# A change to a kernel

A Trainium2 kernel in Tile for eight cores. Each change is traced through the code before it is run; then its result is given, and at the end why.

## The inputs

From the reference program:

~~~python
D_MODEL = 1024
BATCH = 1
SEQ = 1024
DEPTH = 1
SSD_HEADS = 16
SSD_HEAD_DIM = 64
SSD_INNER = SSD_HEADS * SSD_HEAD_DIM
SSD_GROUPS = 2
SSD_STATE = 128
SSD_BC = SSD_GROUPS * SSD_STATE
SSD_CONV = 4
SSD_CONV_DIM = SSD_INNER + 2 * SSD_BC
SSD_CHUNK = 128
DT_MIN = 0.001
DT_MAX = 0.1
ATT_HEADS = 16
ATT_KV_HEADS = 4
ATT_HEAD_DIM = 64
ATT_INNER = ATT_HEADS * ATT_HEAD_DIM
IDX_HEADS = 8
IDX_DIM = 64
TOPK_MAX = 256
Q_BLOCK = 128
MIX_WIDTH = SSD_INNER + ATT_INNER
IN_SPLITS = (SSD_INNER, SSD_CONV_DIM, SSD_HEADS,
             ATT_INNER, ATT_KV_HEADS * ATT_HEAD_DIM, ATT_KV_HEADS * ATT_HEAD_DIM,
             IDX_HEADS * IDX_DIM, IDX_DIM, IDX_HEADS)
D_IN_PROJ = sum(IN_SPLITS)
D_FF = 2816
FFN_CONV = 3
LN_EPS = 1e-5
RMS_EPS = 1e-5
DEEPNORM_ALPHA = (2 * DEPTH) ** 0.25
DEEPNORM_BETA = (8 * DEPTH) ** -0.25
kernel_name = "hymba_ssd_dsa_convffn_deepnorm"
_first_inputs = setup_float32
_narrow_inputs = setup_float32
~~~

The reference program's inputs, by name, type and shape, before any split over the cores:

~~~text
x: bfloat16 [1, 1024, 1024]
w_in: bfloat16 [1, 1024, 4696]
ssd_conv_w: bfloat16 [1, 4, 1536]
ssd_conv_b: bfloat16 [1, 1536]
dt_bias: bfloat16 [1, 16]
a_log: bfloat16 [1, 16]
d_skip: bfloat16 [1, 16]
ssd_norm_g: bfloat16 [1, 1024]
idx_k_norm_g: bfloat16 [1, 64]
idx_k_norm_b: bfloat16 [1, 64]
w_out: bfloat16 [1, 2048, 1024]
ln1_g: bfloat16 [1, 1024]
ln1_b: bfloat16 [1, 1024]
ffn_w_up: bfloat16 [1, 1024, 5632]
ffn_conv_w: bfloat16 [1, 3, 5632]
ffn_conv_b: bfloat16 [1, 5632]
ffn_w_down: bfloat16 [1, 2816, 1024]
ln2_g: bfloat16 [1, 1024]
ln2_b: bfloat16 [1, 1024]
~~~

## The kernel

This version passes the check below.

~~~python
import concourse.bass as bass
from concourse import mybir
from concourse.masks import make_identity
BF = mybir.dt.bfloat16
F32 = mybir.dt.float32
I8 = mybir.dt.int8
I16 = mybir.dt.int16
I32 = mybir.dt.int32
ALU = mybir.AluOpType
ACTF = mybir.ActivationFunctionType
AX = mybir.AxisListType
RG = [list(range(8))]
ALPHA = 2.0 ** 0.25
NEG = -1.0e30
INVIS = -1.875
INVIS_KEY = -0x3FF0
SC_SCALE = 2.0 ** -60
TOPK = 256
MASK8 = -128.0
DMA_DEPTH = 3
def input_shard_spec():
    return {"x": (None, ("core_a", "core_b", "hbm"), None)}
def kernel(tc, ins, outs):
    nc = tc.nc
    V, S, G, PE, SP = nc.vector, nc.scalar, nc.gpsimd, nc.tensor, nc.sync
    out = outs[0]
    x = ins["x"]
    w_in = ins["w_in"][0]
    w_out = ins["w_out"][0]
    w_up = ins["ffn_w_up"][0]
    w_dn = ins["ffn_w_down"][0]
    import contextlib
    es = contextlib.ExitStack()
    with es:
        const = es.enter_context(tc.sbuf_pool(name="const", bufs=1))
        wpool = es.enter_context(tc.sbuf_pool(name="w", bufs=1))
        work = es.enter_context(tc.sbuf_pool(name="work", bufs=1))
        two = es.enter_context(tc.sbuf_pool(name="two", bufs=2))
        psA = es.enter_context(tc.psum_pool(name="psA", bufs=2))
        psB = es.enter_context(tc.psum_pool(name="psB", bufs=2))
        def ps1(shape, dt=F32, tag="ps1"):
            return psA.tile(shape, dt, name=tag, tag=tag)
        def ps2(shape, dt=F32):
            return psB.tile(shape, dt, name="ps2", tag="ps2")
        def wslot(name="wslot"):
            return wpool.tile([128, 8192], BF, name=name, tag="wslot", bufs=8)
        def f4(name):
            return work.tile([128, 1024], F32, name=name, tag="f4", bufs=3)
        def b2(name, dt=BF):
            return work.tile([128, 1024], dt, name=name, tag="b2", bufs=5)
        class Carve:
            def __init__(self, t):
                self.t, self.o = t, 0
            def take(self, n):
                v = self.t[:, self.o:self.o + n]
                self.o += n
                assert self.o <= 8192
                return v
        ident = const.tile([128, 128], BF, name="ident")
        make_identity(nc, ident[:])
        iot = f4("iot")
        G.iota(iot[:], [[1, 1024]], base=0, channel_multiplier=-1, allow_small_or_imprecise_dtypes=True)
        def sync_after(i, trig):
            tc.add_manual_dep(
                i.ins, trig.ins.name,
                mybir.DependencyInfo(mybir.DependencyClass.Sync, mybir.DependencyReason.DATA),
                reason="bandwidth",
            )
        def order(i, prev):
            tc.add_manual_dep(
                i.ins, prev.ins.name,
                mybir.DependencyInfo(mybir.DependencyClass.NoSync, mybir.DependencyReason.DATA),
                reason="order",
            )
        wq_hist = []
        def wload(dst, src):
            i = SP.dma_start(out=dst, in_=src)
            if wq_hist:
                order(i, wq_hist[-1])
            if len(wq_hist) >= DMA_DEPTH:
                sync_after(i, wq_hist[-DMA_DEPTH])
            wq_hist.append(i)
            return i
        def kview(c0, n):
            return w_in[:, c0:c0 + n].rearrange("(k p) c -> p k c", p=128)
        wA = wslot("wA")[:].rearrange("p (k c) -> p k c", c=1024)
        xTall = wslot("xTall")[:].rearrange("p (r f) -> p r f", f=1024)
        wsm = Carve(wslot("wsm"))
        wKW = wsm.take(8 * 72).rearrange("p (k c) -> p k c", c=72)
        wDT = wsm.take(8 * 16).rearrange("p (k c) -> p k c", c=16)
        wBC = wsm.take(8 * 512).rearrange("p (k c) -> p k c", c=512)
        xr = const.tile([128, 1024], BF, name="xr")
        wload(xr[:], x[0])
        wload(wKW, kview(4624, 72))
        wload(wDT, kview(2560, 16))
        SP.dma_start(out=wA[:, :, 512:1024], in_=kview(4112, 512))
        wload(wBC[:, 0:4, :], kview(2048, 512)[:, 0:4, :])
        pid = SP.partition_id()
        pr1 = const.tile([60, 128], BF, name="pr1")
        pr4 = const.tile([24, 128], BF, name="pr4")
        pr2 = const.tile([88, 128], BF, name="pr2")
        pr3 = const.tile([88, 128], BF, name="pr3")
        hb = const.tile([128, 4, 64], BF, name="hb")
        S.dma_start(out=hb[:, 1, :], in_=ins["idx_k_norm_g"][0].partition_broadcast(128))
        S.dma_start(out=hb[:, 2, :], in_=ins["idx_k_norm_b"][0].partition_broadcast(128))
        nhalf = const.tile([128, 1], F32, name="nhalf")
        V.memset(nhalf[:], -0.5)
        warm = work.tile([128, 1], F32, name="warm")
        def preload(func, prevs):
            i = S.activation(warm[:], nhalf[:], func)
            for p in prevs:
                order(i, p)
            return i
        i_pre = preload(ACTF.Exp, [])
        order(S.dma_start(out=pr1[0:48, :], in_=ins["ssd_conv_w"][0].rearrange("j (t p) -> (j t) p", p=128)), i_pre)
        S.dma_start(out=pr1[48:60, :], in_=ins["ssd_conv_b"][0].rearrange("(t p) -> t p", p=128))
        S.dma_start(out=hb[:, 0, 0:16], in_=ins["dt_bias"][0].partition_broadcast(128))
        S.dma_start(out=hb[:, 0, 16:32], in_=ins["a_log"][0].partition_broadcast(128))
        S.dma_start(out=hb[:, 0, 32:48], in_=ins["d_skip"][0].partition_broadcast(128))
        ones1 = const.tile([1, 128], F32, name="ones1")
        V.memset(ones1[:], 1.0)
        onesm = const.tile([128, 128], BF, name="onesm")
        V.memset(onesm[:], 1.0)
        onesf = const.tile([128, 128], F32, name="onesf")
        V.memset(onesf[:], 1.0)
        pidi = const.tile([1, 1], I32, name="pidi")
        vpid = V.partition_id()
        V.store(pidi[:], vpid)
        pidf1 = const.tile([1, 1], F32, name="pidf1")
        V.tensor_copy(pidf1[:], pidi[:])
        p_pid = ps1([128, 1])
        PE.matmul(p_pid[:], ones1[:], pidf1[:], start=True, stop=True)
        pidf = const.tile([128, 1], F32, name="pidf")
        V.tensor_copy(pidf[:], p_pid[:])
        first = const.tile([128, 1], F32, name="first")
        V.tensor_scalar(out=first[:], in0=pidf[:], scalar1=0.5, scalar2=None, op0=ALU.is_ge)
        t128 = const.tile([128, 1], F32, name="t128")
        V.tensor_scalar(out=t128[:], in0=pidf[:], scalar1=128.0, scalar2=None, op0=ALU.mult)
        def rstd(dst, var_ap, scale, eps):
            tmp = work.tile([128, dst.shape[1]], F32, name="rstmp", tag="rstmp%d" % dst.shape[1])
            V.tensor_scalar(out=tmp[:], in0=var_ap, scalar1=scale, scalar2=eps, op0=ALU.mult, op1=ALU.add)
            G.tensor_tensor(out=dst, in0=tmp[:], in1=nhalf[:].to_broadcast([128, dst.shape[1]]), op=ALU.pow)
        def tcols(src, n, name, chained=False):
            p = ps1([128, n], BF)
            i_t = PE.transpose(p[:], src[0:n, :], ident[0:n, 0:n])
            if chained:
                chain(i_t)
            t = const.tile([128, n], F32, name=name)
            S.copy(t[:], p[:])
            return t
        xT = work.tile([128, 1040], BF, name="xT", tag="xt")[:, 0:1024]
        def keep_warm0(n, prev=None):
            p = ps1([128, 512], tag="px")
            for _ in range(n):
                i = PE.matmul(p[:], ident[:], ident[:].unsqueeze(1).to_broadcast([128, 4, 128]), start=True, stop=True)
                if prev is not None:
                    order(i, prev)
            return i
        p_x = ps1([128, 8, 128], BF)
        for k in range(8):
            i_x = PE.transpose(p_x[:, k, :], xr[:, k * 128:(k + 1) * 128], ident[:])
        V.tensor_copy(xT[:, 0:512], p_x[:, 0:4, :].rearrange("p a b -> p (a b)"))
        V.tensor_copy(xT[:, 512:1024], p_x[:, 4:8, :].rearrange("p a b -> p (a b)"))
        def xk(k):
            return xT[:, k * 128:(k + 1) * 128]
        ssd1 = Carve(wslot("ssd1"))
        ssd2 = Carve(wslot("ssd2"))
        LTf = ssd1.take(2048)
        Exf = ssd1.take(2048)
        LT = LTf.rearrange("p (c l) -> p c l", l=128)
        Ex = Exf.rearrange("p (a l) -> p a l", a=2)
        Cpf = ssd1.take(2048)
        Cp = Cpf.rearrange("p (a l) -> p a l", a=2)
        xdt = ssd1.take(1024)
        xw = ssd1.take(1024)
        pre = ssd2.take(1028)
        brow = ssd2.take(1024)
        xrow = ssd2.take(1024)
        incl = ssd2.take(1024).rearrange("p (a d c) -> p a d c", a=2, c=8)
        xTh = ssd2.take(8 * 131).rearrange("p (k f) -> p k f", f=131)
        bco = ssd2.take(4 * 131).rearrange("p (t f) -> p t f", f=131)
        cmask = brow
        cbT = ssd2.take(1024).rearrange("p (c l) -> p c l", l=128)
        G.tensor_copy(xTh[:, :, 3:131], xT.rearrange("p (k f) -> p k f", f=128))
        def allgather(dst, src):
            with tc.collective(replica_groups=RG, shared_outs=[dst], sems=1) as cc:
                (recv,) = cc.sems
                inc = cc.remote_dma_broadcast_einops(dst, src, remote_sem=recv, repeat="R p f -> S p R f")
                cc.wait_inc(recv, inc, acquire=[dst])
                return cc.last_trigger
        def alltoall(dst, src):
            with tc.collective(replica_groups=RG, shared_outs=[dst], sems=1) as cc:
                (recv,) = cc.sems
                inc = cc.remote_dma_broadcast_einops(dst, src, remote_sem=recv, rearrange="R p S f -> S p R f")
                trig = cc.last_trigger
                cc.wait_inc(recv, inc, acquire=[dst])
                return trig
        def exchange(pairs):
            with tc.collective(replica_groups=RG, shared_outs=[d for d, _ in pairs], sems=len(pairs)) as cc:
                incs = [cc.remote_dma_broadcast_einops(d, a, remote_sem=sm, rearrange="R p S f -> S p R f") for (d, a), sm in zip(pairs, cc.sems)]
                for (d, _), n, sm in zip(pairs, incs, cc.sems):
                    cc.wait_inc(sm, n, acquire=[d])
        p_ki = ps1([128, 72])
        for k in range(8):
            i_kim = PE.matmul(p_ki[:], xk(k), wKW[:, k, :], start=(k == 0), stop=(k == 7))
        wi = const.tile([128, 8], F32, name="wi")
        V.tensor_copy(wi[:], p_ki[:, 64:72])
        st = work.tile([128, 6], F32, name="st")
        mv = work.tile([128, 2], F32, name="mv")
        V.bn_stats(st[:], p_ki[:, 0:64])
        V.bn_aggr(mv[:], st[:])
        dsend = const.tile([128, 8, 4], BF, name="dsend")
        drecv = const.tile([128, 8, 4], BF, name="drecv")
        p_dt = ps1([128, 8, 2])
        for k in range(8):
            i_dt = PE.matmul(p_dt[:].rearrange("p s a -> p (s a)"), xk(k), wDT[:, k, :], start=(k == 0), stop=(k == 7))
        i_w = keep_warm0(4, i_dt)
        rki = work.tile([128, 1], F32, name="rki")
        rstd(rki[:], mv[:, 1:2], 1.0, 1e-5)
        V.tensor_copy(dsend[:, :, 0:2], p_dt[:])
        V.tensor_tensor(out=dsend[:, :, 2:4], in0=p_dt[:], in1=dsend[:, :, 0:2], op=ALU.subtract)
        kin = work.tile([128, 64], F32, name="kin")
        V.tensor_scalar(out=kin[:], in0=p_ki[:, 0:64], scalar1=mv[:, 0:1], scalar2=rki[:], op0=ALU.subtract, op1=ALU.mult)
        V.tensor_tensor(out=kin[:], in0=kin[:], in1=hb[:, 1, :], op=ALU.mult)
        ki2 = work.tile([128, 2, 64], BF, name="ki2")
        V.tensor_tensor(out=ki2[:], in0=kin[:].unsqueeze(1).to_broadcast([128, 2, 64]),
                        in1=hb[:, 2, :].unsqueeze(1).to_broadcast([128, 2, 64]), op=ALU.add)
        p_kt = ps1([128, 128], BF)
        i_kt = PE.transpose(p_kt[:], ki2[:].rearrange("p a b -> p (a b)"), ident[:])
        ki_send = const.tile([128, 128], BF, name="ki_send")
        i_ki = V.tensor_copy(ki_send[:], p_kt[:])
        kiT = const.tile([128, 8, 128], BF, name="kiT", tag="t2a")
        early = work.tile([128, 4096], BF, name="early", tag="c8")
        dcv = early[:, 0:2560].rearrange("p (i f) -> p i f", f=128)
        qiz = early[:, 2560:3584].rearrange("p (c h f) -> p c h f", c=4, h=2)
        pc1 = tcols(pr1, 60, "pc1")
        gp = G.partition_id()
        gprev = (gp + 7) % 8
        pcx = const.tile([128, 5], F32, name="pcx")
        G.tensor_copy(pcx[:].unsqueeze(2), pc1[:].rearrange("p (j t) -> p j t", t=12)[:, :, bass.ds(gp, 1)])
        with tc.collective(replica_groups=RG, shared_outs=[xTall, kiT[:], drecv[:]], sems=3) as cc:
            sem_x, sem_k, sem_d = cc.sems
            inc_k = cc.remote_dma_broadcast_einops(kiT[:], ki_send[:], remote_sem=sem_k, repeat="R p f -> S p R f")
            inc_d = cc.remote_dma_broadcast_einops(drecv[:], dsend[:], remote_sem=sem_d, rearrange="R p S f -> S p R f")
            inc_x = cc.remote_dma_broadcast_einops(xTall, xT, remote_sem=sem_x, repeat="R p f -> S p R f")
            trig_x = cc.last_trigger
            cc.wait_inc(sem_k, inc_k, acquire=[kiT[:]])
            cc.wait_inc(sem_d, inc_d, acquire=[drecv[:]])
            for i in list(range(4, 20)) + list(range(4)):
                j, t = i % 4, i // 4
                wcol = pc1[:, j * 12 + 7 + t:j * 12 + 8 + t] if t else pcx[:, j:j + 1]
                i_pool = G.tensor_scalar(out=dcv[:, i, :], in0=ident[:], scalar1=wcol, scalar2=1.0, op0=ALU.mult, op1=ALU.mult)
                order(i_pool, trig_x)
            wait_x = cc.wait_inc(sem_x, inc_x, acquire=[xTall])
            order(wait_x, i_pool)
        order(G.tensor_scalar(out=xTh[:, :, 0:3], in0=xTall[:, bass.ds(gprev, 1), :].rearrange("p o (k f) -> p (o k) f", f=128)[:, :, 125:128],
                              scalar1=first[:], scalar2=1.0, op0=ALU.mult, op1=ALU.mult), wait_x)
        dtx = work.tile([128, 8, 2], F32, name="dtx")
        order(G.tensor_tensor(out=dtx[:], in0=drecv[:, :, 0:2], in1=drecv[:, :, 2:4], op=ALU.add), wait_x)
        G.tensor_tensor(out=dtx[:], in0=dtx[:], in1=hb[:, 0, bass.ds(gp * 2, 2)].unsqueeze(1).to_broadcast([128, 8, 2]), op=ALU.add)
        dtx = dtx[:].rearrange("p c a -> p (c a)")
        dta = work.tile([128, 16], F32, name="dta")
        dtm = work.tile([128, 16], F32, name="dtm")
        alog = work.tile([128, 2], F32, name="alog")
        G.tensor_scalar(out=dta[:], in0=dtx, scalar1=0.0, scalar2=-2.0, op0=ALU.max, op1=ALU.mult)
        G.tensor_tensor(out=dta[:], in0=dta[:], in1=dtx, op=ALU.add)
        order(G.tensor_copy(alog[:], hb[:, 0, bass.ds(gp * 2 + 16, 2)]), wait_x)
        i_pool = G.tensor_scalar(out=dtm[:], in0=dtx, scalar1=0.0, scalar2=1.0, op0=ALU.max, op1=ALU.mult)
        def wslice(c0):
            t = wsm.take(1024).rearrange("p (k c) -> p k c", c=128)
            return t, wload(t, w_in[:, bass.ds(c0, 128)].rearrange("(k p) c -> p k c", p=128))
        V.memset(qiz, 0.0)
        p_qi = ps1([128, 4, 128], tag="px")
        for ct in range(4):
            for k in range(8):
                i_m = PE.matmul(p_qi[:, ct, :], wA[:, k, 512 + ct * 128:640 + ct * 128], xk(k), start=(k == 0), stop=(k == 7))
                if ct == 0 and k == 0:
                    order(i_m, i_kt)
        i_qz = S.copy(qiz[0:64, :, 0, :], p_qi[0:64])
        V.tensor_copy(qiz[64:128, :, 1, :], p_qi[64:128])
        sync_after(wload(wBC[:, 4:8, :], kview(2048, 512)[:, 4:8, :]), i_qz)
        wXS, _ = wslice(1024 + pid * 128)
        wload(wA[:, :, 0:512], kview(3600, 512))
        wQ, _ = wslice(2576 + pid * 128)
        wZ, _ = wslice(pid * 128)
        fcw = ins["ffn_conv_w"][0].rearrange("j (t p) -> (j t) p", p=128)
        SP.dma_start(out=pr4[0:8, :], in_=ins["ln1_g"][0].rearrange("(t p) -> t p", p=128))
        SP.dma_start(out=pr4[8:16, :], in_=ins["ln1_b"][0].rearrange("(t p) -> t p", p=128))
        SP.dma_start(out=pr4[16:24, :], in_=ins["ssd_norm_g"][0].rearrange("(t p) -> t p", p=128))
        SP.dma_start(out=pr2[:], in_=fcw[0:88, :])
        SP.dma_start(out=pr3[0:44, :], in_=fcw[88:132, :])
        SP.dma_start(out=pr3[44:88, :], in_=ins["ffn_conv_b"][0].rearrange("(t p) -> t p", p=128))
        dg = b2("dg")
        for h in range(8):
            order(V.tensor_scalar(out=dg[:, h * 128:(h + 1) * 128], in0=ident[:], scalar1=wi[:, h:h + 1], scalar2=SC_SCALE, op0=ALU.mult, op1=ALU.mult), i_ki)
        order(V.tensor_scalar(out=cmask, in0=iot[:], scalar1=t128[:], scalar2=INVIS, op0=ALU.is_gt, op1=ALU.mult), i_ki)
        tri = const.tile([128, 128], F32, name="tri")
        i_tri = V.tensor_scalar(out=tri[:], in0=iot[:, 0:128], scalar1=0.0, scalar2=None, op0=ALU.is_ge)
        order(i_tri, i_ki)
        mneg = const.tile([128, 128], BF, name="mneg")
        order(V.tensor_scalar(out=mneg[:], in0=iot[:, 0:128], scalar1=0.0, scalar2=NEG, op0=ALU.is_lt, op1=ALU.mult), i_ki)
        sel = const.tile([48, 16], BF, name="sel")
        order(V.tensor_tensor(out=sel[:], in0=ident[0:48, 0:16], in1=ident[0:48, 16:32], op=ALU.add), i_ki)
        V.tensor_tensor(out=sel[:], in0=sel[:], in1=ident[0:48, 32:48], op=ALU.add)
        dD = const.tile([128, 2, 64], BF, name="dD")
        i_dD = V.tensor_tensor(out=dD[:], in0=ident[:].rearrange("p (a d) -> p a d", a=2),
                        in1=hb[:, 0, bass.ds(vpid * 2 + 32, 2)].unsqueeze(2).to_broadcast([128, 2, 64]), op=ALU.mult)
        dd_op = i_dD
        order(V.memset(pre[:, 0:3], 0.0), i_ki)
        bsend = xdt.rearrange("p (g s f) -> p g s f", g=2, f=128)
        csend = xw.rearrange("p (g s f) -> p g s f", g=2, f=128)
        ksend = Cpf[0:64, 0:1024].rearrange("p (s f) -> p s f", f=128)
        vsend = Cpf[:, 1024:1536].rearrange("p (s f) -> p s f", f=64)
        p_sc = ps2([128, 1024])
        kiTf = kiT[:].rearrange("p r f -> p (r f)")
        pe_last = i_m
        rl = {}
        def chain(i):
            nonlocal pe_last
            order(i, pe_last)
            pe_last = i
        i_ra = i_rv = None
        class Chained:
            def matmul(self, *a, **k):
                i = PE.matmul(*a, **k)
                chain(i)
                return i
            def transpose(self, *a, **k):
                i = PE.transpose(*a, **k)
                chain(i)
                return i
        PC = Chained()
        def idx_qk(h, hf):
            nonlocal i_ra, i_rv
            p_s = ps1([128, 512], tag="ps1" if h % 2 else "px")
            chain(PE.matmul(p_s[:], qiz[:, h // 2, h % 2, :], kiTf[:, hf * 512:(hf + 1) * 512], start=True, stop=True))
            rl[h, hf] = two.tile([128, 1024], BF, name="relu", tag="pT" if hf else "pr")
            if hf == 0:
                i_ra = S.activation(rl[h, hf][:, 0:512], p_s[:], ACTF.Relu)
            else:
                i_rv = V.tensor_scalar(out=rl[h, hf][:, 0:512], in0=p_s[:], scalar1=0.0, scalar2=None, op0=ALU.max)
        for h in range(2):
            for hf in range(2):
                idx_qk(h, hf)
        for h in range(8):
            for hf in range(2):
                chain(PE.matmul(p_sc[:, hf * 512:(hf + 1) * 512], dg[:, h * 128:(h + 1) * 128], rl[h, hf][:, 0:512],
                                start=(h == 0), stop=(h == 7), skip_group_check=True))
                if h < 6:
                    idx_qk(h + 2, hf)
        i_sc = pe_last
        scb = b2("scb")
        V.tensor_tensor(out=scb[:], in0=p_sc[:], in1=cmask, op=ALU.add)
        raw = scb[:].bitcast(I16)
        key = b2("key", I16)
        u = f4("u")
        V.tensor_scalar(out=u[:], in0=raw, scalar1=-1.0, scalar2=-32768.0, op0=ALU.mult, op1=ALU.add)
        order(dd_op, V.tensor_tensor(out=key[:], in0=raw, in1=u[:], op=ALU.max))
        ta = work.tile([128, 1], F32, name="ta")
        cnt = work.tile([128, 1], F32, name="cnt")
        inc = work.tile([128, 1], F32, name="inc")
        junk = b2("junk")
        V.memset(ta[:], 0.0)
        with tc.high_priority():
            for b in range(14, -1, -1):
                V.tensor_scalar(out=junk[:], in0=key[:], scalar1=ta[:], scalar2=None, op0=ALU.is_ge, op1=ALU.add, accum_out=cnt[:])
                V.tensor_scalar(out=inc[:], in0=cnt[:], scalar1=TOPK - 0.5, scalar2=float(2 ** b), op0=ALU.is_ge, op1=ALU.mult)
                V.scalar_tensor_tensor(out=ta[:], in0=inc[:], scalar=-float(2 ** (b - 1)) if b > 0 else -1.0, in1=ta[:], op0=ALU.add, op1=ALU.add)
            need = work.tile([128, 1], F32, name="need")
            nv = work.tile([128, 1], F32, name="nv")
            eq = b2("eq")
            cum = b2("cum", I16)
            k2 = b2("k2", I16)
            V.tensor_scalar(out=junk[:], in0=key[:], scalar1=ta[:], scalar2=None, op0=ALU.is_gt, op1=ALU.add, accum_out=cnt[:])
            V.tensor_scalar(out=nv[:], in0=ta[:], scalar1=INVIS_KEY + 0.5, scalar2=None, op0=ALU.is_ge)
            V.tensor_scalar(out=need[:], in0=cnt[:], scalar1=-1.0, scalar2=float(TOPK), op0=ALU.mult, op1=ALU.add)
            V.tensor_tensor(out=need[:], in0=need[:], in1=nv[:], op=ALU.mult)
            V.tensor_scalar(out=eq[:], in0=key[:], scalar1=ta[:], scalar2=None, op0=ALU.is_equal)
            V.tensor_tensor_scan(out=cum[:], data0=eq[:], data1=eq[:], initial=0.0, op0=ALU.add, op1=ALU.bypass)
            V.scalar_tensor_tensor(out=k2[:], in0=cum[:], scalar=need[:], in1=key[:], op0=ALU.is_le, op1=ALU.add)
            mb = const.tile([128, 1024], I8, name="mb")
            i_mb = V.tensor_scalar(out=mb[:], in0=k2[:], scalar1=ta[:], scalar2=MASK8, op0=ALU.is_le, op1=ALU.mult)
        xbcT = work.tile([128, 3, 1024], BF, name="xbcT", tag="t6")
        for bi in range(2):
            p_bc = ps1([128, 2, 131], tag="px" if bi else "ps1")
            for g in range(2):
                for k in range(8):
                    PC.matmul(p_bc[:, g, :], wBC[:, k, bi * 256 + g * 128:bi * 256 + (g + 1) * 128], xTh[:, k, :], start=(k == 0), stop=(k == 7))
            S.copy(bco[:, bi * 2:bi * 2 + 2, :], p_bc[:])
        order(S.activation(dta[:], dta[:], ACTF.Exp), i_ra)
        ea_log = work.tile([128, 2], F32, name="ea_log")
        i_m = S.activation(ea_log[:], alog[:], ACTF.Exp)
        order(i_m, i_ra)
        i_ln = S.activation(dta[:], dta[:], ACTF.Ln, bias=1.0)
        order(i_ln, i_m)
        dt = work.tile([128, 16], F32, name="dt")
        G.tensor_tensor(out=dt[:], in0=dtm[:], in1=dta[:], op=ALU.add)
        dtA = work.tile([128, 16], F32, name="dtA")
        G.tensor_tensor(out=dtA[:].rearrange("p (c a) -> p c a", a=2), in0=dt[:].rearrange("p (c a) -> p c a", a=2),
                        in1=ea_log[:].unsqueeze(1).to_broadcast([128, 8, 2]), op=ALU.mult)
        lnd = work.tile([128, 16], F32, name="lnd")
        G.tensor_scalar(out=lnd[:], in0=dt[:], scalar1=1e-30, scalar2=1.0, op0=ALU.max, op1=ALU.mult)
        i_ln = S.activation(lnd[:], lnd[:], ACTF.Ln)
        i_pre = preload(ACTF.Silu, [i_ln])
        def project(w, hf):
            p = ps1([128, 512])
            for k in range(8):
                PC.matmul(p[:], w[:, k, :], xTall[:, hf * 4:(hf + 1) * 4, k * 128:(k + 1) * 128], start=(k == 0), stop=(k == 7))
            return p
        def proj_xs(hf):
            p = project(wXS, hf)
            S.copy(pre[:, 3 + hf * 512:3 + (hf + 1) * 512], p[:])
        p_a = ps2([128, 2, 16])
        PC.matmul(p_a[:, 0, :], tri[:], dtA[:], start=True, stop=True)
        PC.matmul(p_a[:, 1, :], onesf[:], dtA[:], start=True, stop=True)
        acs = work.tile([128, 16], F32, name="acs")
        nacs = work.tile([128, 16], F32, name="nacs")
        V.tensor_copy(nacs[:], p_a[:, 0, :])
        dte = work.tile([128, 16], F32, name="dte")
        V.tensor_tensor(out=dte[:], in0=nacs[:], in1=p_a[:, 1, :], op=ALU.subtract)
        G.tensor_scalar(out=acs[:], in0=nacs[:], scalar1=-1.0, scalar2=1.0, op0=ALU.mult, op1=ALU.mult)
        acs3 = work.tile([128, 48], BF, name="acs3")
        rem = work.tile([128, 16], F32, name="rem")
        G.tensor_copy(acs3[:, 0:16], acs[:])
        G.tensor_tensor(out=rem[:], in0=acs[:], in1=acs3[:, 0:16], op=ALU.subtract)
        G.tensor_copy(acs3[:, 16:32], rem[:])
        G.tensor_tensor(out=acs3[:, 32:48], in0=rem[:], in1=acs3[:, 16:32], op=ALU.subtract)
        nacs2 = work.tile([128, 16], F32, name="nacs2")
        G.tensor_tensor(out=nacs2[:], in0=nacs[:], in1=lnd[:], op=ALU.add)
        proj_xs(0)
        for bi, dst in enumerate((bsend, csend)):
            p_cv = ps1([128, 2, 128], tag="px" if bi else "ps1")
            for g in range(2):
                t = bi * 2 + g
                for j in range(4):
                    PC.matmul(p_cv[:, g, :], dcv[:, 4 + t * 4 + j, :], bco[:, t, j:j + 128], start=(j == 0), stop=(j == 3))
            for g in range(2):
                t = bi * 2 + g
                i_bcs = S.activation(dst[:, g], p_cv[:, g, :].unsqueeze(1).to_broadcast([128, 4, 128]), ACTF.Silu, bias=pc1[:, 56 + t:57 + t])
                order(i_bcs, i_pre)
        acsT = work.tile([48, 128], BF, name="acsT")
        p_at = ps1([48, 128], BF, tag="px")
        PC.transpose(p_at[:], acs3[:], ident[:])
        V.tensor_copy(acsT[:], p_at[:])
        proj_xs(1)
        p_c0 = ps2([128, 1024])
        for hf in range(2):
            for j in range(4):
                PC.matmul(p_c0[:, hf * 512:(hf + 1) * 512], dcv[:, j, :], pre[:, j + hf * 512:j + hf * 512 + 512], start=(j == 0), stop=(j == 3))
        i_sx = S.activation(xbcT[:, 0, :], p_c0[:], ACTF.Silu, bias=pcx[:, 4:5])
        order(i_sx, i_bcs)
        order(S.activation(dte[:], dte[:], ACTF.Exp), i_sx)
        dtw = work.tile([128, 16], F32, name="dtw")
        G.tensor_tensor(out=dtw[:], in0=dte[:], in1=dt[:], op=ALU.mult)
        dec = work.tile([128, 16], F32, name="dec")
        order(S.activation(dec[:], p_a[:, 1, :], ACTF.Exp, scale=-1.0), i_sx)
        G.memset(dec[:, 0:2], 0.0)
        dec8 = f4("dec8")
        G.tensor_copy(dec8[:].rearrange("p (a d c) -> p a d c", a=2, c=8),
                      dec[:].rearrange("p (c a) -> p a c", a=2).unsqueeze(2).to_broadcast([128, 2, 64, 8]))
        qT = const.tile([128, 1024], BF, name="qT")
        def proj_q(hf):
            p = project(wQ, hf)
            S.activation(qT[:, hf * 512:(hf + 1) * 512], p[:], ACTF.Copy, scale=2.0 ** -64)
        exps = []
        def exps_c(a):
            for c4 in range(2):
                p_e = ps1([128, 4, 128], tag="px")
                for cc in range(4):
                    ca = (c4 * 4 + cc) * 2 + a
                    PC.matmul(p_e[:, cc, :], sel[:, ca:ca + 1].to_broadcast([48, 128]), acsT[:], start=True, stop=True)
                exps.append(S.activation(Ex[:, a, c4 * 512:(c4 + 1) * 512], p_e[:].rearrange("p a b -> p (a b)"), ACTF.Exp))
        def exps_l(q4):
            p_l = ps1([128, 4, 128], tag="px")
            PC.matmul(p_l[:], ident[:], mneg[:].unsqueeze(1).to_broadcast([128, 4, 128]), start=True, stop=False, skip_group_check=True)
            for hh in range(4):
                PC.matmul(p_l[:, hh, :], sel[:, q4 * 4 + hh:q4 * 4 + hh + 1].to_broadcast([48, 128]), acsT[:], start=False, stop=True, skip_group_check=True)
            for hh in range(4):
                h = q4 * 4 + hh
                exps.append(S.activation(LT[:, h, :], p_l[:, hh, :], ACTF.Exp, bias=nacs2[:, h:h + 1]))
        def rows(dst, t):
            p_t = ps1([128, 8, 128], BF, tag="px")
            for c in range(8):
                PC.transpose(p_t[:, c, :], xbcT[:, t, c * 128:(c + 1) * 128], ident[:])
            S.copy(dst, p_t[:].rearrange("p a b -> p (a b)"))
        def cb_rows(c4):
            p_cb = ps1([128, 4, 128], tag="px")
            for cc in range(4):
                sl = slice((c4 * 4 + cc) * 128, (c4 * 4 + cc + 1) * 128)
                PC.matmul(p_cb[:, cc, :], xbcT[:, 1, sl], xbcT[:, 2, sl], start=True, stop=True)
            S.copy(cbT[:, c4 * 4:(c4 + 1) * 4, :], p_cb[:])
        LT4 = LT.rearrange("p (c a) l -> p c a l", a=2)
        exps_c(0)
        zs = const.tile([128, 1024], BF, name="zs", tag="t2b")
        p_z = ps2([128, 1024])
        def proj_z(hf):
            for k in range(8):
                PC.matmul(p_z[:, hf * 512:(hf + 1) * 512], wZ[:, k, :], xTall[:, hf * 4:(hf + 1) * 4, k * 128:(k + 1) * 128], start=(k == 0), stop=(k == 7))
        proj_z(0)
        rows(xrow, 0)
        exps_c(1)
        proj_z(1)
        exps_l(0)
        exps_l(1)
        p_k = ps1([128, 2, 128])
        for t in range(2):
            for k in range(8):
                PC.matmul(p_k[:, t, :], wA[:, k, t * 128:(t + 1) * 128], xk(k), start=(k == 0), stop=(k == 7))
        for t in range(2):
            for hh in range(2):
                S.copy(ksend[:, t * 4 + hh * 2:t * 4 + hh * 2 + 2, :], p_k[hh * 64:(hh + 1) * 64, t, :].unsqueeze(1).to_broadcast([64, 2, 128]))
        p_v = ps1([128, 4, 64], tag="px")
        for k in range(8):
            PC.matmul(p_v[:].rearrange("p a b -> p (a b)"), xk(k), wA[:, k, 256:512], start=(k == 0), stop=(k == 7))
        S.copy(vsend.rearrange("p (n s) f -> p n s f", s=2), p_v[:].unsqueeze(2).to_broadcast([128, 4, 2, 64]))
        kT = const.tile([128, 2, 1024], BF, name="kT")
        order(G.memset(kT[64:128, 0, :], 0.0), i_pool)
        order(G.memset(kT[0:64, 1, :], 0.0), i_pool)
        Vt = const.tile([128, 8, 66], BF, name="Vt")
        V.memset(Vt[:, :, 64:65], 1.0)
        exchange([(xbcT[:, 1, :].rearrange("p (r f) -> p r f", f=128), bsend.rearrange("p g s f -> p (g s) f")), (xbcT[:, 2, :].rearrange("p (r f) -> p r f", f=128), csend.rearrange("p g s f -> p (g s) f")), (kT[0:64, 0, :].rearrange("p (r f) -> p r f", f=128), ksend), (Vt[:, :, 0:64], vsend)])
        i_kt1 = V.tensor_copy(kT[64:128, 1, :], kT[0:64, 0, :])
        order(i_kt1, i_mb)
        proj_q(0)
        exps_l(2)
        exps_l(3)
        proj_q(1)
        tz = f4("tz")
        S.activation(tz[:], p_z[:], ACTF.Tanh, scale=0.5)
        order(V.scalar_tensor_tensor(out=zs[:], in0=tz[:], scalar=1.0, in1=p_z[:], op0=ALU.add, op1=ALU.mult), i_mb)
        cb_rows(0)
        cb_rows(1)
        rows(brow, 1)
        pc4 = tcols(pr4, 24, "pc4", True)
        pc2 = tcols(pr2, 88, "pc2", True)
        pc3 = tcols(pr3, 88, "pc3", True)
        G.tensor_tensor(out=xw.rearrange("p (h d) -> p h d", d=64), in0=xrow.rearrange("p (h d) -> p h d", d=64),
                        in1=dtw[:].unsqueeze(2).to_broadcast([128, 16, 64]), op=ALU.mult)
        for a in range(2):
            G.tensor_tensor(out=Cp[:, a, :], in0=Ex[:, a, :], in1=xbcT[:, 2, :], op=ALU.mult)
        for a in range(2):
            order(V.tensor_tensor(out=LT4[:, :, a, :], in0=LT4[:, :, a, :], in1=cbT, op=ALU.mult), i_kt1)
        for a in range(2):
            p_st = ps1([128, 64, 8], tag="px")
            for c in range(8):
                PC.matmul(p_st[:, :, c], brow[:, c * 128:(c + 1) * 128], xw[:, c * 128 + a * 64:c * 128 + (a + 1) * 64], start=True, stop=True)
            i_m = V.tensor_tensor_scan(out=incl[:, a].rearrange("p d c -> p (d c)"), data0=dec8[:, a * 512:(a + 1) * 512],
                                       data1=p_st[:].rearrange("p d c -> p (d c)"), initial=0.0, op0=ALU.mult, op1=ALU.add)
            order(i_m, i_mb)
        mall = work.tile([128, 8, 1024], I8, name="mall", tag="c8")
        trig_m = allgather(mall[:], mb[:])
        wO = []
        for c in range(2):
            t = wslot()[:].rearrange("p (k c) -> p k c", c=1024)
            for k in range(0, 8, 2):
                wload(t[:, k:k + 2, :], w_out[(c * 8 + k) * 128:(c * 8 + k + 2) * 128, :].rearrange("(k p) c -> p k c", p=128))
            wO.append(t)
        wU, wD = [], []
        def load_up(c):
            nt = 4 if c < 5 else 2
            t = wslot()[:].rearrange("p (k f) -> p k f", f=1024)
            tv = t[:, :, 0:2 * nt * 128].rearrange("p k (b f) -> p k b f", b=2)
            src = w_up.rearrange("(k p) (b f) -> k p b f", p=128, b=2)
            for k in range(8):
                wload(tv[:, k], src[k, :, :, c * 512:c * 512 + nt * 128])
            wU.append(tv)
        def load_dn(c):
            n = 8 if c < 2 else 6
            t = wslot()[:].rearrange("p (k f) -> p k f", f=1024)
            for k in range(0, n, 2):
                wload(t[:, k:k + 2, :], w_dn[(c * 8 + k) * 128:(c * 8 + k + 2) * 128, :].rearrange("(k p) c -> p k c", p=128))
            wD.append(t)
        load_up(0)
        sync_after(wq_hist[-4], trig_m)
        load_up(1)
        load_up(2)
        load_dn(0)
        load_up(3)
        load_up(4)
        rsum = work.tile([128, 16], F32, name="rsum")
        nmax = work.tile([128, 16], F32, name="nmax")
        yaT = work.tile([128, 8, 128], BF, name="yaT", tag="ys")
        items = [(j, a) for j in (2, 7, 3, 6, 4, 5, 1, 0) for a in range(2)]
        yall = two.tile([128, 8, 2, 64], BF, name="yall", tag="pr")
        a_m, a_s, a_t, a_y, a_p, a_ps = {}, {}, {}, {}, {}, {}
        def att_scores(i):
            j, a = items[i]
            n = 128 * (j + 1)
            p_s = a_ps[i] = ps2([128, 1024])
            for h0 in range(0, n, 512):
                h1 = min(n, h0 + 512)
                PC.matmul(p_s[:, h0:h1], qT[:, j * 128:(j + 1) * 128], kT[:, a, h0:h1], start=True, stop=True)
        def att_exp(i):
            j, a = items[i]
            n = 128 * (j + 1)
            p_s = a_ps.pop(i)
            c = slice(j * 2 + a, j * 2 + a + 1)
            sm = f4("sm")
            a_m[i] = V.tensor_tensor_reduce(out=sm[:, 0:n], in0=p_s[:, 0:n], in1=mall[:, j, 0:n], scale=-(2.0 ** 61), scalar=3.0e38,
                                   op0=ALU.add, op1=ALU.min, accum_out=nmax[:, c])
            pr = sm[:].bitcast(BF)
            S.activation(pr[:, 0:n], sm[:, 0:n], ACTF.Exp, bias=nmax[:, c], scale=-1.0)
            a_s[i] = pr
        def att_transpose(i):
            j, a = items[i]
            pr = a_s.pop(i)
            p_pt = ps1([128, 8, 128], BF, tag="px")
            for t in range(j + 1):
                PC.transpose(p_pt[:, t, :], pr[:, t * 128:(t + 1) * 128], ident[:])
            pT = two.tile([128, 8, 128], BF, name="pT", tag="pT")
            if a == 0:
                V.tensor_copy(pT[:, 0:j + 1, :], p_pt[:, 0:j + 1, :])
            else:
                S.copy(pT[:, 0:j + 1, :], p_pt[:, 0:j + 1, :])
            a_t[i] = pT
        def att_values(i):
            j, a = items[i]
            pT = a_t.pop(i)
            if a == 0:
                a_p[0] = ps1([128, 2, 66])
            p_y = a_p[0]
            for t in range(j + 1):
                PC.matmul(p_y[:, a, 0:65], pT[:, t, :], Vt[:, t, 0:65], start=(t == 0), stop=(t == j))
            if a == 1:
                V.reciprocal(rsum[:, j * 2:j * 2 + 2], p_y[:, :, 64])
                V.tensor_tensor(out=yall[:, j], in0=p_y[:, :, 0:64], in1=rsum[:, j * 2:j * 2 + 2].unsqueeze(2).to_broadcast([128, 2, 64]), op=ALU.mult)
        def att_out(j0, j1):
            p_yt = ps1([128, 8, 128], BF)
            for j in range(j0, j1):
                PC.transpose(p_yt[:, j, :], yall[:, j].rearrange("p a d -> p (a d)"), ident[:])
            return S.copy(yaT[:, j0:j1, :], p_yt[:, j0:j1, :])
        n_it = len(items)
        for i in range(2):
            att_scores(i)
            att_exp(i)
        ysend = work.tile([128, 1024], BF, name="ysend", tag="ys")
        def gated_y(hf):
            p_y = ps1([128, 512])
            PC.matmul(p_y[:], dD[:].rearrange("p a d -> p (a d)"), xbcT[:, 0, hf * 512:(hf + 1) * 512], start=True, stop=False, skip_group_check=True)
            for cc in range(4):
                c = hf * 4 + cc
                sl = slice(cc * 128, (cc + 1) * 128)
                for a in range(2):
                    ps = slice(a * 64, (a + 1) * 64)
                    PC.matmul(p_y[ps, sl], xrow[:, c * 128 + a * 64:c * 128 + (a + 1) * 64], LT[:, c * 2 + a, :], start=False, stop=True, skip_group_check=True)
                    if c:
                        PC.matmul(p_y[ps, sl], incl[:, a, :, c - 1], Cp[:, a, c * 128:(c + 1) * 128], start=False, stop=True, skip_group_check=True)
            i_ys = V.scalar_tensor_tensor(out=ysend[:, hf * 512:(hf + 1) * 512], in0=p_y[:], scalar=0.5, in1=zs[:, hf * 512:(hf + 1) * 512], op0=ALU.mult, op1=ALU.mult)
            order(i_ys, a_m[1])
        def att_step(i):
            if i + 2 < n_it:
                att_scores(i + 2)
            if 0 <= i - 1 < n_it:
                att_transpose(i - 1)
            if i + 2 < n_it:
                att_exp(i + 2)
            if 0 <= i - 2 < n_it:
                att_values(i - 2)
            if i == n_it - 1:
                att_out(2, 8)
        gated_y(0)
        att_step(0)
        gated_y(1)
        att_step(1)
        yrS = const.tile([128, 8, 128], BF, name="yrS", tag="t2a")
        alltoall(yrS[:], ysend[:].rearrange("p (s f) -> p s f", s=8))
        sq = b2("sq")
        G.tensor_tensor(out=sq[:], in0=yrS[:].rearrange("p r f -> p (r f)"), in1=yrS[:].rearrange("p r f -> p (r f)"), op=ALU.mult)
        gT = b2("gT")
        G.tensor_tensor(out=gT[:].rearrange("p (r f) -> p r f", r=8), in0=yrS[:], in1=pc4[:, 16:24].unsqueeze(2).to_broadcast([128, 8, 128]), op=ALU.mult)
        rgb = work.tile([128, 2, 128], F32, name="rgb")
        def ssd_norm():
            p_q = ps1([128, 258])
            for g in range(2):
                for t in range(4):
                    PC.matmul(p_q[:, 256 + g:257 + g], sq[:, (g * 4 + t) * 128:(g * 4 + t + 1) * 128], onesm[:, 0:1], start=(t == 0), stop=(t == 3))
            rg = work.tile([128, 2], F32, name="rg")
            rg2 = work.tile([128, 4], BF, name="rg2")
            rstd(rg[:], p_q[:, 256:258], 1.0 / 512, 1e-5)
            G.tensor_copy(rg2[:, 0:2], rg[:])
            G.tensor_tensor(out=rg2[:, 2:4], in0=rg[:], in1=rg2[:, 0:2], op=ALU.subtract)
            return p_q, rg2
        def ssd_scale(p_q, rg2):
            for g in range(2):
                for h in range(2):
                    PC.matmul(p_q[:, g * 128:(g + 1) * 128], rg2[:, h * 2 + g:h * 2 + g + 1].to_broadcast([128, 128]), ident[:], start=(h == 0), stop=(h == 1))
            S.copy(rgb[:], p_q[:, 0:256].rearrange("p (g f) -> p g f", g=2))
            G.tensor_tensor(out=gT[:].rearrange("p (g r f) -> p g r f", g=2, f=128), in0=gT[:].rearrange("p (g r f) -> p g r f", g=2, f=128),
                            in1=rgb[:].unsqueeze(2).to_broadcast([128, 2, 4, 128]), op=ALU.mult)
        p_m = []
        def ssd_out(n):
            for _ in range(n):
                hf, t = divmod(o_n[0], 8)
                if t == 0:
                    p_m.append(ps2([128, 512]))
                PC.matmul(p_m[hf][:], gT[:, t * 128:(t + 1) * 128], wO[0][:, t, hf * 512:(hf + 1) * 512], start=(t == 0), stop=False, skip_group_check=True)
                o_n[0] += 1
        o_n = [0]
        for i in range(2, n_it + 2):
            att_step(i)
            if i == 6:
                p_qr = ssd_norm()
            if i in (16, 17):
                ssd_out(2)
            if i == 7:
                ssd_scale(*p_qr)
        preload(ACTF.Silu, [att_out(0, 2)])
        def keep_warm(n):
            p = ps1([128, 512])
            for _ in range(n):
                PC.matmul(p[:], ident[:], wO[1][:, 0, 0:512], start=True, stop=True)
        ssd_out(16 - o_n[0])
        yrA = const.tile([128, 8, 128], BF, name="yrA", tag="t2b")
        trig_a = alltoall(yrA[:], yaT[:])
        load_dn(1)
        sync_after(wq_hist[-4], trig_a)
        load_up(5)
        load_dn(2)
        lnb = work.tile([128, 4, 1024], BF, name="lnb", tag="c8")
        for i, nm in enumerate(("ln1_g", "ln1_b", "ln2_g", "ln2_b")):
            wload(lnb[:, i, :], ins[nm][0].partition_broadcast(128))
        r1 = work.tile([128, 1024], F32, name="r1", tag="r1")
        st2 = work.tile([128, 2, 6], F32, name="st2")
        mv2 = work.tile([128, 2], F32, name="mv2")
        for hf in range(2):
            sl = slice(hf * 512, (hf + 1) * 512)
            for t in range(8):
                PC.matmul(p_m[hf][:], yrA[:, t, :], wO[1][:, t, sl], start=False, stop=(t == 7), skip_group_check=True)
            V.scalar_tensor_tensor(out=r1[:, sl], in0=xr[:, sl], scalar=ALPHA, in1=p_m[hf][:], op0=ALU.mult, op1=ALU.add)
            V.bn_stats(st2[:, hf, :], r1[:, sl])
        V.bn_aggr(mv2[:], st2[:].rearrange("p a b -> p (a b)"))
        rs1 = work.tile([128, 1], F32, name="rs1")
        rstd(rs1[:], mv2[:, 1:2], 1.0, 1e-5)
        zn = b2("zn")
        for hf in range(2):
            sl = slice(hf * 512, (hf + 1) * 512)
            V.tensor_scalar(out=zn[:, sl], in0=r1[:, sl], scalar1=mv2[:, 0:1], scalar2=rs1[:], op0=ALU.subtract, op1=ALU.mult)
        keep_warm(12)
        hT = work.tile([128, 8, 130], BF, name="hT", tag="xt")
        for hf in range(2):
            p_ht = ps1([128, 4, 128], BF, tag="px" if hf else "ps1")
            for tt in range(4):
                t = hf * 4 + tt
                PC.transpose(p_ht[:, tt, :], zn[:, t * 128:(t + 1) * 128], ident[:])
            for tt in range(4):
                t = hf * 4 + tt
                if hf:
                    V.tensor_scalar(out=hT[:, t, 2:130], in0=p_ht[:, tt, :], scalar1=pc4[:, t:t + 1], scalar2=pc4[:, 8 + t:9 + t], op0=ALU.mult, op1=ALU.add)
                else:
                    i_hT = S.activation(hT[:, t, 2:130], p_ht[:, tt, :], ACTF.Identity, scale=pc4[:, t:t + 1], bias=pc4[:, 8 + t:9 + t])
        hsend = work.tile([128, 16], BF, name="hsend")
        V.tensor_copy(hsend[:].rearrange("p (a b) -> p a b", b=2), hT[:, :, 128:130])
        hall = work.tile([128, 8, 16], BF, name="hall")
        allgather(hall[:], hsend[:])
        prevcore = (vpid + 7) % 8
        V.tensor_scalar(out=hT[:, :, 0:2], in0=hall[:, bass.ds(prevcore, 1), :].rearrange("p o (a b) -> p (o a) b", b=2),
                        scalar1=first[:], scalar2=None, op0=ALU.mult)
        hrow = f4("hrow")
        r2 = r1
        aT = work.tile([128, 22, 128], BF, name="aT", tag="t6")
        p_f = [ps2([128, 512]) for _ in range(2)]
        def cw(j, t):
            i = j * 44 + t
            return pc2[:, i:i + 1] if i < 88 else pc3[:, i - 88:i - 87]
        def down(i, hf):
            PE.matmul(p_f[hf][:], aT[:, i, :], wD[i // 8][:, i % 8, hf * 512:(hf + 1) * 512], start=(i == 0), stop=(i == 21))
        p_us = {}
        def conv_gate(i):
            p_u = p_us[i]
            ub = two.tile([128, 2, 128], F32, name="ub", tag="ub")
            for bb in range(2):
                t = bb * 22 + i
                S.activation(ub[:, bb, :], p_u[:, bb, 2:130], ACTF.Identity, scale=cw(2, t), bias=pc3[:, 44 + t:45 + t])
                V.scalar_tensor_tensor(out=ub[:, bb, :], in0=p_u[:, bb, 1:129], scalar=cw(1, t), in1=ub[:, bb, :], op0=ALU.mult, op1=ALU.add)
                V.scalar_tensor_tensor(out=ub[:, bb, :], in0=p_u[:, bb, 0:128], scalar=cw(0, t), in1=ub[:, bb, :], op0=ALU.mult, op1=ALU.add)
            sg = two.tile([128, 128], F32, name="sg", tag="sg")
            S.activation(sg[:], ub[:, 0, :], ACTF.Silu)
            i_a = G.tensor_tensor(out=aT[:, i, :], in0=sg[:], in1=ub[:, 1, :], op=ALU.mult)
            if 10 <= i < 18:
                n, q = divmod(i - 10, 4)
                sl = slice(q * 256, (q + 1) * 256)
                i_h = G.tensor_tensor(out=hrow[:, sl], in0=hrow[:, sl] if n else zn[:, sl], in1=lnb[:, n, sl], op=ALU.add if n else ALU.mult)
                order(i_h, i_a)
        for i in range(22):
            p_u = ps1([128, 2, 130], tag="px" if i % 2 else "ps1")
            for bb in range(2):
                for k in range(8):
                    if i < 2:
                        PE.matmul(p_u[:, bb, 2:130], wU[i // 4][:, k, bb, (i % 4) * 128:(i % 4 + 1) * 128], hT[:, k, 2:130], start=(k == 0), stop=(k == 7))
                        continue
                    PE.matmul(p_u[:, bb, :], wU[i // 4][:, k, bb, (i % 4) * 128:(i % 4 + 1) * 128], hT[:, k, :], start=(k == 0), stop=(k == 7))
            p_us[i] = p_u
            if i == 0:
                continue
            if i == 1:
                for ii in range(2):
                    for bb in range(2):
                        for k in range(8):
                            PE.matmul(p_us[ii][:, bb, 0:2], wU[0][:, k, bb, ii * 128:(ii + 1) * 128], hT[:, k, 0:2], start=(k == 0), stop=(k == 7))
                conv_gate(0)
            conv_gate(i)
            if i >= 4:
                down(i - 4, 0)
                down(i - 4, 1)
        for i in range(18, 22):
            for hf in range(2):
                down(i, hf)
        st3 = work.tile([128, 2, 6], F32, name="st3")
        mv3 = work.tile([128, 2], F32, name="mv3")
        for hf in range(2):
            sl = slice(hf * 512, (hf + 1) * 512)
            V.scalar_tensor_tensor(out=r2[:, sl], in0=hrow[:, sl], scalar=ALPHA, in1=p_f[hf][:], op0=ALU.mult, op1=ALU.add)
            V.bn_stats(st3[:, hf, :], r2[:, sl])
        V.bn_aggr(mv3[:], st3[:].rearrange("p a b -> p (a b)"))
        rs2 = work.tile([128, 1], F32, name="rs2")
        rstd(rs2[:], mv3[:, 1:2], 1.0, 1e-5)
        zo = b2("zo")
        for hf in range(2):
            sl = slice(hf * 512, (hf + 1) * 512)
            V.scalar_tensor_tensor(out=r2[:, sl], in0=r2[:, sl], scalar=mv3[:, 0:1], in1=lnb[:, 2, sl], op0=ALU.subtract, op1=ALU.mult)
        for hf in range(2):
            sl = slice(hf * 512, (hf + 1) * 512)
            V.scalar_tensor_tensor(out=zo[:, sl], in0=r2[:, sl], scalar=rs2[:], in1=lnb[:, 3, sl], op0=ALU.mult, op1=ALU.add)
        every = wslot()[:].rearrange("p (r f) -> p r f", r=8)
        allgather(every, zo[:])
        SP.dma_start(out=out[0].rearrange("(r p) f -> p r f", r=8), in_=every)
~~~

## The check

Each version is built for the chip and then run in the instruction-level simulator with its race detector on. The run must end, and the outputs must be finite and agree with the reference within bounds. A version can fail by a data race, a semaphore race, a deadlock, NaN or inf, wrong values, a read of memory that it has not written, or a refusal by the build. The simulator fills memory that was never written with NaN and refuses most reads of bytes that still belong to an earlier tile. Tile gives a tile its slot at its first write; tiles of one tag take their slots in the order in which the code first writes them, while other ready work may be reordered; a deadlock over slots is found when the kernel is built.

## Change 1, to the kernel above

~~~diff
--- before.py
+++ after.py
@@ -1,5 +1,6 @@
 import concourse.bass as bass
 from concourse import mybir
+from concourse.libnrt import PhysicalAddress, get_dma_mask_from_physical, logical_to_physical_core_id
 from concourse.masks import make_identity
 BF = mybir.dt.bfloat16
 F32 = mybir.dt.float32
@@ -821,6 +822,17 @@
         for hf in range(2):
             sl = slice(hf * 512, (hf + 1) * 512)
             V.scalar_tensor_tensor(out=zo[:, sl], in0=r2[:, sl], scalar=rs2[:], in1=lnb[:, 3, sl], op0=ALU.mult, op1=ALU.add)
-        every = wslot()[:].rearrange("p (r f) -> p r f", r=8)
-        allgather(every, zo[:])
-        SP.dma_start(out=out[0].rearrange("(r p) f -> p r f", r=8), in_=every)
+        every = wslot()[:].rearrange("p (h r f) -> p h r f", h=2, r=8)
+        with tc.collective(replica_groups=RG, shared_outs=[every], sems=2) as cc:
+            for arm in tc.SwitchCoreId([mybir.EngineType.Pool], n=256):
+                rank = arm.logical % 8
+                first, phys = arm.logical - rank, lambda lg: logical_to_physical_core_id(lg, arm.node_id_4, trn_type="TRN2")
+                root = PhysicalAddress.from_phys(phys(first))
+                masks = [get_dma_mask_from_physical(phys(first + r), root.phys) for r in range(8)]
+                for hf in range(2):
+                    cc.remote_dma(every[:, hf, rank, :], zo[:, hf * 512:(hf + 1) * 512], remote_sem=cc.sems[hf], pid=root.pnc, routing_id=root.rid, dma_engine_mask=masks[rank])
+                    if rank == 0:
+                        cc.wait_inc(cc.sems[hf], sum(bin(m).count("1") for m in masks), acquire=[every[:, hf]])
+        with tc.If(pid == 0):
+          for hf in range(2):
+            SP.dma_start(out=out[0, :, hf * 512:(hf + 1) * 512].rearrange("(r p) f -> p r f", r=8), in_=every[:, hf])
~~~

### Trace

1. Hunks in order.
 - Hunk 1 imports `PhysicalAddress`, `get_dma_mask_from_physical` and `logical_to_physical_core_id`. No chip memory is touched.
 - Hunk 2 views the last `wslot` as `[128, 2, 8, 512]` instead of `[128, 8, 1024]`.
 - It replaces `allgather(every, zo[:])` by a collective with two semaphores, whose sends are made per arm of a `SwitchCoreId` on Pool.
 - It puts the waits in the `rank == 0` arms only.
 - It splits the output DMA into two column halves under `tc.If(pid == 0)`. No PSUM bank and no new pool tag is involved.

2. Names and Python order. Does `first, phys = arm.logical - rank, lambda lg: ...` parse as intended? The lambda body is one call whose commas are inside its parentheses, so the tuple has two members: an integer and a function. The function is used within the same trip of the loop, so `arm` has not moved on. `first` now hides the `[128, 1]` tile of that name. Its readers are the `xTh` scaling and `scalar1=first[:]` for `hT[:, :, 0:2]`, both traced earlier, and nothing after the switch reads the tile. `pid` is `SP.partition_id()` from the top and is not rebound; the keyword `pid=root.pnc` is only a call argument. `S`, `V` and `SP` are unchanged.

3. Shapes and bytes. 2 * 8 * 512 = 8192 elements, which is the slot's row. For `rank` 0 and `hf` 0 the destination `every[:, 0, 0, :]` covers elements 0 to 511; for `rank` 3 and `hf` 1 it covers 4096 + 1536 = 5632 to 6143; for `rank` 7 and `hf` 1 it covers 7680 to 8191. The sixteen pieces tile the row with no overlap. Each source is `zo[:, hf * 512:(hf + 1) * 512]`, `[128, 512]` bf16, matching its destination in shape and dtype. Each partition comes from dim 0 only, as the SBUF page of the Trainium skill demands.

4. The store. `out[0, :, hf * 512:(hf + 1) * 512].rearrange("(r p) f -> p r f", r=8)` is `[128, 8, 512]`, and `every[:, hf]` is `[128, 8, 512]`. Row block r comes from rank r, columns hf*512 on. The old code put rank r's `[128, 1024]` rows at the same r. Placement is therefore the same, and both halves together cover 1024 by 1024. On root, every element of `out` is named once.

5. Writers of what is sent. `zo` is written by two VectorE instructions, one per half, and each send reads one half. Both halves are traced before the collective, so the sends depend on those writes through the tile's access history. The write of half 0 touches columns 0 to 511 and the first send reads the same columns. This closes on `out=zo[:, sl]` standing above `with tc.collective`.

6. Semaphore values. Rank r sends to root with `dma_engine_mask=masks[r]`, computed from `phys(first + r)` to `root.phys`. All arms of one group compute the same eight masks, since `first` is the group's base. The DMA page of the Trainium skill says each engine that takes part adds one when its data has landed. The wait is `sum(bin(m).count("1") for m in masks)`, the sum over all eight senders, root included. If each mask has, say, two bits, every sender adds 2 and the wait is 16; the sum follows the masks whatever their sizes.

7. Could a wait be met by the wrong increments? The warning on that DMA page is about two DMAs sharing one semaphore while the wait is for a part of the total. Here the total of all senders to one half is awaited, and half 1 has its own `cc.sems[1]`. A fast sender's half 1 raises only `sems[1]`. No partial count can satisfy the wait, and no later round uses these semaphores.

8. Order within the root arm. It runs: send half 0, wait `sems[0]`, send half 1, wait `sems[1]`. Can this stall? Ranks 1 to 7 issue both sends with no wait between them, so the first wait needs only their half 0 sends and root's own, which precedes it. The root's second send follows and no other rank awaits it. No cycle appears in the printed lines. How `remote_dma` triggers its queued descriptors is not printed.

9. Non-root cores. They receive nothing into `every` and no increment on either semaphore, so having no wait leaves nothing pending. Their `every` has no local writer, but the only reader is inside `tc.If(pid == 0)`, which is not taken there. Hence no unwritten bytes are read. Logical ids are reduced by `% 8`; `pid` 0 corresponds to rank 0 given groups `list(range(8))`.

10. Slot of `every`. It is the next `wslot` tile, as in the earlier version, and takes over a slot of an old weight tile. Remote writes into root's slot must await root's release; `shared_outs=[every]` still names the whole tile to the collective. The ready exchange behind it is not printed, but it is made by the same call that the earlier collectives use.

11. The read on root. The SP stores read `every[:, 0]` and `every[:, 1]`. Each is preceded by a Pool wait with `acquire=[every[:, hf]]`. That acquire stands in one kind of arm, and root runs that arm. The SP DMA is traced after the switch and Tile orders it behind the acquire, so the reads follow the landed data. `SP.dma_start` with bf16 on both sides, as before, needs no cast.

12. Output on the other seven cores. Formerly every core wrote its whole `out`; now only `pid == 0` does. Are the other cores' copies compared? If each were examined, unwritten DRAM would show NaN. The printed lines do not say which core's `out` is read. All former copies were identical, so one copy carries the full result. This remains the open doubt.

13. Weighing. Shapes, placement, counts and orders agree on paper. The riskiest new access is the SP read of `every[:, hf]`, closed by `cc.wait_inc(cc.sems[hf], sum(...), acquire=[every[:, hf]])` in the root's arm. What remains is the unwritten `out` on seven cores, which would appear as NaN, and builder rules for waits inside an arm, which are not visible. The forecast is a pass, with moderate confidence.

Verdict before the run: it passes the check (chance of passing: 66 in 100).

### Result

The version passed the check.

## Why change 1 passed

A near version deadlocked:

~~~text
concourse.bass_interp.DeadlockException: Deadlock detected!
 Core 0 deadlocked waiting for Sem104 (collective_3_88), sem=112 is_ge 144 in instruction I-6266
 Core 0 deadlocked waiting for Sem97 (barrier_Pool_Activation_PE_DVE_SP_release), sem=0 is_ge 1 in instruction I-5097
~~~

From that version to this one:

~~~diff
--- before.py
+++ after.py
@@ -827,10 +827,11 @@
             for arm in tc.SwitchCoreId([mybir.EngineType.Pool], n=256):
                 rank = arm.logical % 8
-                root = PhysicalAddress.from_phys(logical_to_physical_core_id(arm.logical - rank, arm.node_id_4, trn_type="TRN2"))
-                mask = get_dma_mask_from_physical(arm.pa.phys, root.phys)
+                first, phys = arm.logical - rank, lambda lg: logical_to_physical_core_id(lg, arm.node_id_4, trn_type="TRN2")
+                root = PhysicalAddress.from_phys(phys(first))
+                masks = [get_dma_mask_from_physical(phys(first + r), root.phys) for r in range(8)]
                 for hf in range(2):
-                    cc.remote_dma(every[:, hf, rank, :], zo[:, hf * 512:(hf + 1) * 512], remote_sem=cc.sems[hf], pid=root.pnc, routing_id=root.rid, dma_engine_mask=mask)
+                    cc.remote_dma(every[:, hf, rank, :], zo[:, hf * 512:(hf + 1) * 512], remote_sem=cc.sems[hf], pid=root.pnc, routing_id=root.rid, dma_engine_mask=masks[rank])
                     if rank == 0:
-                        cc.wait_inc(cc.sems[hf], 8 * bin(mask).count("1"), acquire=[every[:, hf]])
+                        cc.wait_inc(cc.sems[hf], sum(bin(m).count("1") for m in masks), acquire=[every[:, hf]])
         with tc.If(pid == 0):
           for hf in range(2):
~~~

The tightest place is the count in the root's arm. Every core sends both halves with its own `masks[rank]`. The DMA page says each engine used posts one increment, so what reaches the root's semaphore is the sum of eight popcounts. The line `sum(bin(m).count("1") for m in masks)` forms exactly that sum, with every mask taken from `phys(first + r)` to `root.phys`.

The near version announced `8 * bin(mask).count("1")`, the root's own popcount times eight. Its run stopped at `sem=112 is_ge 144` on `collective_3_88`: 32 increments that no sender would make. Thus the eight popcounts cannot all equal the root's. How the 144 divides between this count, any earlier base and padding at the join is not printed. The barrier line is likely the consequence.

`wait_inc` executes nothing in the arm; it announces the count, and the SP stores, which read `every[:, hf]` after the join, wait for it. The join pads arms with a smaller total, so the seven cores that receive nothing do not hang, and at the kernel's end every announced count is met. The sixteen destination pieces do not overlap, and each half has its own semaphore. The deciding rule, that an announced count must equal the increments sent, is shown by the code and the message together.

On a chip. No chip run of this version is shown, and a pass in the simulator leaves that open.

The trace in hindsight. Step 6 decided it: the sum follows the masks, whatever their sizes.

Step 8 is false: "It runs: send half 0, wait `sems[0]`, send half 1, wait `sems[1]`". Without `block_collective=True` the wait only announces, and it does not hold the second send. Step 11 is false: "Each is preceded by a Pool wait"; no Pool wait runs, and the SP reads themselves wait for the count. Step 9 is false: "no increment on either semaphore"; no remote one arrives, but the join pads those cores up to the largest announced total.

The pass settles the doubt of steps 12 and 13: the check accepts `out` stored only under `pid == 0`. Step 10 rested on an unprinted ready exchange.

To carry over. When a gather is rewritten as per-core sends with computed DMA engine masks, check that the announced count is the sum of every sender's own popcount, not one core's popcount times the number of senders.
